# A change to a kernel

A Trainium2 kernel in raw Bass. Each change is traced through the code before it is run; then its result is given, and at the end why.

## The inputs

From the reference program:

~~~python
D_MODEL = 1024
BATCH = 1
SEQ = 256
DEPTH = 2
ATT_HEAD_DIM = D_MODEL // 16
FOX_HEADS = 4
MLSTM_HEADS = 4
MLSTM_HEAD_DIM = D_MODEL // 8
MOBA_HEADS = 4
FOX_W = FOX_HEADS * ATT_HEAD_DIM
MLSTM_W = MLSTM_HEADS * MLSTM_HEAD_DIM
MOBA_W = MOBA_HEADS * ATT_HEAD_DIM
MIX_W = FOX_W + MLSTM_W + MOBA_W
IN_SPLITS = [FOX_W, FOX_W, FOX_W, FOX_HEADS,
             MLSTM_W, MLSTM_W, MLSTM_W, MLSTM_HEADS, MLSTM_HEADS, MLSTM_W,
             MOBA_W, MOBA_W, MOBA_W]
IN_W = sum(IN_SPLITS)
ROPE_DIM = ATT_HEAD_DIM // 4
ROPE_THETA = 500000.0
Q_BLOCK = 128
MLSTM_CHUNK = 128
CONV_WIDTH = 4
MOBA_BLOCK = 256
MOBA_TOPK = 3
N_GROUPS = 4
EXPERTS_PER_GROUP = 8
N_EXPERTS = N_GROUPS * EXPERTS_PER_GROUP
EXPERT_TOPK = 2
D_EXPERT = 512
MOE_BLOCK = 128
ALPHA = (2 * DEPTH) ** 0.25
BETA = (8 * DEPTH) ** -0.25
EPS = 1e-5
kernel_name = 'hymba_fox_mlstm_moba_hmoe_deepnorm'
_drawn_inputs = setup_inputs
def setup_inputs(seed: int = 0) -> dict:
    key = jax.random.key(seed)
    ks = jax.random.split(key, 24)
    nrm = lambda k, shape, scale: jax.random.normal(k, shape, jnp.float32) * scale
    L, D = DEPTH, D_MODEL
    return {
        'x': nrm(ks[0], (BATCH, SEQ, D), 1.0),
        'positions': jnp.broadcast_to(jnp.arange(SEQ, dtype=jnp.int32)[None, :], (BATCH, SEQ)),
        'w_in': nrm(ks[1], (L, D, IN_W), D ** -0.5),
        'b_fox_f': 1.0 + nrm(ks[2], (L, FOX_HEADS), 0.1),
        'b_mlstm_i': nrm(ks[3], (L, MLSTM_HEADS), 0.1),
        'b_mlstm_f': 3.0 + nrm(ks[4], (L, MLSTM_HEADS), 0.5),
        'conv_w': nrm(ks[5], (L, CONV_WIDTH, 2 * MLSTM_W), CONV_WIDTH ** -0.5),
        'g_fox': 1.0 + nrm(ks[6], (L, FOX_W), 0.1),
        'g_mlstm': 1.0 + nrm(ks[7], (L, MLSTM_W), 0.1),
        'g_moba': 1.0 + nrm(ks[8], (L, MOBA_W), 0.1),
        'w_out': nrm(ks[9], (L, MIX_W, D), MIX_W ** -0.5 * BETA),
        'ln1_g': 1.0 + nrm(ks[10], (L, D), 0.1),
        'ln1_b': nrm(ks[11], (L, D), 0.02),
        'w_grp': nrm(ks[12], (L, D, N_GROUPS), D ** -0.5),
        'b_grp': nrm(ks[13], (L, N_GROUPS), 0.01),
        'w_exp_router': nrm(ks[14], (L, D, N_GROUPS, EXPERTS_PER_GROUP), D ** -0.5),
        'b_exp_router': nrm(ks[15], (L, N_GROUPS, EXPERTS_PER_GROUP), 0.01),
        'w_gate': nrm(ks[16], (L, N_EXPERTS, D, D_EXPERT), D ** -0.5),
        'w_up': nrm(ks[17], (L, N_EXPERTS, D, D_EXPERT), D ** -0.5),
        'w_down': nrm(ks[18], (L, N_EXPERTS, D_EXPERT, D), D_EXPERT ** -0.5 * BETA),
        'ln2_g': 1.0 + nrm(ks[19], (L, D), 0.1),
        'ln2_b': nrm(ks[20], (L, D), 0.02),
    }
def setup_inputs(seed=0):
    import zlib
    import numpy as np
    out = dict(_drawn_inputs(seed))
    spreads = {}
    factors = {'b_fox_f': 3.953, 'b_mlstm_i': 64.0, 'b_grp': 39.542, 'b_exp_router': 15.067}
    for name, (base, spread) in spreads.items():
        noise = np.random.default_rng([zlib.crc32(name.encode()), seed]).standard_normal(out[name].shape)
        drawn = base * np.exp(spread * noise) if base else spread * noise
        out[name] = jnp.asarray(drawn.astype(out[name].dtype))
    for name, factor in factors.items():
        out[name] = (out[name] * factor).astype(out[name].dtype)
    return out
~~~

## The kernel

This version passes the check below. Parts that the changes do not touch are left out, as marked.

~~~python
from contextlib import ExitStack
import math
import concourse.bass as bass
from concourse import mybir
ALU = mybir.AluOpType
ACT = mybir.ActivationFunctionType
F32 = mybir.dt.float32
BF16 = mybir.dt.bfloat16
I32 = mybir.dt.int32
AXX = mybir.AxisListType.X
P = 128
SEQ, D, DEPTH = 256, 1024, 2
TT = SEQ // P
KT = D // P
FH, FD = 4, 64
# ... lines 16 to 18 left out
NG, EG, NE, DE = 4, 8, 32, 512
FT = DE // P
SLOTS = 64
EXTRA = 8
# ... lines 23 to 36 stand in the diff
DVE_READ = [1, 2, 3, 4, 5, 6, 7, 7]
# ... lines 38 to 44 left out
        self.eng, self.sem, self.base, self.n = eng, sem, base, 0
# ... lines 46 to 58 left out
    return FH * FD + MH * MD + (j - FH) * FD
# ... lines 60 to 68 stand in the diff
    return max(j + 1 - 2 * FH, 0)
def mixer_order():
# ... lines 71 to 74 left out
    for c in range(8):
        for part in range(4):
# ... lines 77 to 80 left out
                    yield "conv", 0, tap
# ... lines 82 to 90 stand in the diff
def build(nc, A, out):
    ctx = ExitStack()
    with ctx:
        def sb(name, shape, dt=F32):
# ... lines 95 to 104 stand in the diff
        lent = ring[:, 8:10, :].rearrange("p s n -> p (s n)")
# ... lines 106 to 117 left out
        tri_incl = sb("tri_incl", [P, P])
# ... lines 119 to 122 left out
        tri65 = sb("tri65", [NE, 2 * NE + 1])
        pcol_i = sb("pcol_i", [P, 1], I32)
        pcol = sb("pcol", [P, 1])
        ones = sb("ones", [P, 1])
        ge = sb("ge", [P, 2, KT])
# ... lines 128 to 166 left out
        oh = bufr[:, 328:456].rearrange("p (i t n) -> p i t n", i=2, t=TT)
        mall = bufr[:, 200:264].rearrange("p (t n) -> p t n", t=TT)
        dd = sb("dd", [P, TT, 1])
        ex = sb("ex", [P, TT, 1])
        wgt = sb("wgt", [P, 2, TT, 1])
# ... lines 172 to 177 stand in the diff
        sel = bufr[:, 456:584].rearrange("p (i t n) -> p i t n", i=2, t=TT)
        dsort = sb("dsort", [P, 2, TT, 1])
        first = sb("first", [P, 2, TT, 1])
        beyond = sb("beyond", [P, 2, TT, 1])
        wst = sb("wst", [1, NE])
        tabx = sb("tabx", [1, EXTRA])
        tabw = sb("tabw", [1, ENTRIES + 1], I32)
# ... lines 185 to 187 left out
        total = sb("total", [1, 1])
# ... lines 189 to 194 left out
        lnp = ring[:, 0, 0:2 * D].rearrange("p (i n) -> p i n", i=2)
        v = bufb[:, :].rearrange("p (t n) -> p t n", t=TT)
# ... lines 197 to 212 stand in the diff
        w2 = bufr[:, 768:1024]
# ... lines 214 to 218 left out
        desc_i = bufc[:, 512:512 + NE].bitcast(I32)
# ... lines 220 to 227 stand in the diff
        consts_ready = sem("consts_ready")
# ... lines 229 to 237 left out
        proj = sem("proj")
# ... lines 239 to 242 left out
        rows_out, rows_in, zeroed, masks_made = sem("rows_out"), sem("rows_in"), sem("zeroed"), sem("masks_made")
# ... lines 244 to 257 left out
        masks_ready, counts, cnt_ready = sem("masks_ready"), sem("counts"), sem("cnt_ready")
        novt_ready, starts_ps, over_ps = sem("novt_ready"), sem("starts_ps"), sem("over_ps")
        dst_ready, rows_ps, rows_dve, rows_act = sem("dst_ready"), sem("rows_ps"), sem("rows_dve"), sem("rows_act")
        table_ready = sem("table_ready")
        iota_int, iota_ready = sem("iota_int"), sem("iota_ready")
        first_ready = sem("first_ready")
# ... lines 264 to 269 stand in the diff
        combined, silued, h_ready, h_tr, hT_ready = sem("combined"), sem("silued"), sem("h_ready"), sem("h_tr"), sem("hT_ready")
# ... lines 271 to 273 left out
        dve_held, act_held, pe_held, pool_held = sem("dve_held"), sem("act_held"), sem("pe_held"), sem("pool_held")
        gate_rows = nc.dram_tensor("gate_rows", (8, SEQ), F32).ap()
        block = ctx.enter_context(nc.Block())
        def bc(ap, shape):
            return ap.to_broadcast(shape)
        def slot(s, n=CH):
            return ring[:, s, 0:KT * n].rearrange("p (k n) -> p k n", k=KT)
        @block.sync
        def _(sp):
            with nc.allow_non_contiguous_dma(reason="256 positions"):
                sp.dma_start(pos_i[:, :], A["positions"][0].rearrange("(t p) -> p t", p=P)).then_inc(pos_in, 16)
            sp.dma_start(x[:, :, :], A["x"][0].rearrange("(t p) d -> p t d", p=P)).then_inc(x_in, 16)
            def load_chunk(l, c):
                s = slot(SLOT_OF[c])
                if c >= 8:
                    src = A["w_out"][l].rearrange("(k p) n -> p k n", k=KT)[:, :, (c - 8) * CH:(c - 7) * CH]
                    sp.dma_start(s[:, :, :], src).then_inc(chunk_in[c], 16)
                    return
                at = 0
                for a, b in COLS[c]:
# ... lines 294 to 395 stand in the diff
                sp.dma_start(lnp[:, i, :], A[name][DEPTH - 1:DEPTH].to_broadcast([P, D])).then_inc(ln_in, 16)
            for n, (tt, half) in enumerate(((1, 0), (1, 1), (0, 0), (0, 1))):
                cols = slice(half * CH, (half + 1) * CH)
                sp.wait_ge(x_done, n + 1)
                sp.dma_start(out[0].rearrange("(t p) d -> t p d", p=P)[tt][:, cols], x[:, tt, cols]).then_inc(out_sem, 16)
            sp.wait_ge(out_sem, 16 * 2 * TT)
        @block.gpsimd
        def _(pool):
# ... lines 404 to 434 left out
            for l in range(DEPTH):
# ... lines 436 to 460 left out
                def powers(n, of, to):
                    pool.wait_ge(var_ready, 6 * l + n + 1)
                    g.tensor_tensor(to, of, bc(mhalf[:, 0:1], of.shape) if len(of.shape) == 2 else
                                    bc(mhalf[:, :].unsqueeze(2), of.shape), ALU.pow).then_inc(rstd_ready, 1)
                def pick(r, dynamic, only=range(2)):
                    for q in only:
                        i = bass.ds(2 * dynamic + q, 1) if dynamic is not None else slice(2 * r + q, 2 * r + q + 1)
# ... lines 468 to 489 stand in the diff
                            pool.sem_inc(pool_held, 1)
                            pick(b, r + b)
                pool.wait_ge(rows_in, 16 * (l + 1))
# ... lines 493 to 516 left out
        def _(act):
# ... lines 518 to 529 left out
            for l in range(DEPTH):
# ... lines 531 to 629 left out
                def normalise(q):
                    for tt in range(TT if q == 0 or l < DEPTH - 1 else 1):
                        act.wait_ge(stats_ready, 4 * l + 2 * q + tt + 1)
                        for half in range(TT - tt):
                            last = a.activation(x[:, tt, half * CH:(half + 1) * CH], ps[2 * half + tt][:, :], ACT.Identity,
                                                bias=nmr[:, tt:tt + 1], scale=rstd[:, tt:tt + 1])
# ... lines 636 to 638 left out
                act.wait_ge(gdiff, l + 1)
# ... lines 640 to 649 stand in the diff
                done = act.value_load(tabi[0:1, DONE:DONE + 1], min_val=0, max_val=DEPTH * ENTRIES // 2)
# ... lines 651 to 665 stand in the diff
                normalise(1)
                assert st.n == ACT_LAYER_STEPS, st.n
        @block.vector
        def _(dve):
# ... lines 670 to 702 left out
            for l in range(DEPTH):
# ... lines 704 to 894 left out
                for k in range(2):
# ... lines 896 to 900 left out
                    if k == 0:
                        st(d.scalar_tensor_tensor(emk[:, :, :], oh[:, 0], -3 * BIG, emk[:, :, :], ALU.mult, ALU.add))
                d.tensor_tensor(mall[:, :, :], oh[:, 0], oh[:, 1], ALU.add).then_inc(masks_ready, 1)
# ... lines 904 to 953 stand in the diff
                st(last)
                st(d.tensor_reduce(first[:, :, :, :], sel[:, :, :, :], AXX, ALU.add))
                dve.wait_ge(gexp, l + 1)
# ... lines 957 to 973 stand in the diff
                st(d.tensor_tensor(cmp8[:, :, :], cmp8[:, :, :], bc(wst[:, :].unsqueeze(1), [1, EXTRA, NE]), ALU.mult))
# ... lines 975 to 980 left out
                d.tensor_scalar(tabf[:, PAIRS:PAIRS + 1], tabf[:, GROUPS:GROUPS + 1], float(BODY), float(FIRST + 1), ALU.mult, ALU.add)
# ... lines 982 to 987 stand in the diff
                d.tensor_copy(pcur[:, :], pcol[:, :])
# ... lines 989 to 993 left out
# ... lines 994 to 1001 stand in the diff
                    d.tensor_tensor(hid, sil, ps[5][:, :], ALU.mult).then_inc(h_ready, 1)
# ... lines 1003 to 1008 left out
                    sp_(d.tensor_scalar(pcur[:, :], pcur[:, :], float(2 * SLOTS), None, ALU.add))
# ... lines 1010 to 1015 stand in the diff
# ... lines 1016 to 1024 left out
                dve.sem_inc(dve_held, 1)
# ... lines 1026 to 1053 left out
        def _(pe):
            t = nc.tensor
            def keep_warm(bank, n, cols=CH, at=0):
                for _ in range(n):
                    t.matmul(ps[bank][:, at:at + cols], identb[:, :], bc(identb[:, 0:1], [P, cols]), start=True, stop=True)
# ... lines 1059 to 1073 left out
            for l in range(DEPTH):
# ... lines 1075 to 1190 left out
                def residual(tt):
                    for k in range(KT):
                        t.matmul(ps[2 * (k // 4) + tt][:, (k % 4) * P:(k % 4 + 1) * P], xT[:, k, tt * P:(tt + 1) * P],
                                 alpha_i[:, :], start=(k % 4 == 0), stop=False)
# ... lines 1195 to 1229 left out
                t.matmul(ps[4][0:NE, 0:P], mall[:, 1, :], bc(ones[:, :], [P, P]), start=False, stop=True).then_inc(counts, 1)
                t.matmul(ps[5][:, 0:NE], tri_incl[:, :], mall[:, 0, :], start=True, stop=True)
# ... lines 1232 to 1253 stand in the diff
                        pe.wait_ge(made, n + (l + 2))
# ... lines 1255 to 1258 left out
                def combine_last(n):
                    pe.wait_ge(wt_ready, n + l + 1)
                    for tt in range(TT):
                        for half, made in ((0, y_dve), (1, y_act)):
                            if tt == 0:
                                pe.wait_ge(made, n + l + 1)
# ... lines 1265 to 1272 stand in the diff
                            rest()
                        if copied and k % 2 == 0:
# ... lines 1275 to 1281 stand in the diff
                def turn(n):
# ... lines 1283 to 1286 left out
                def down(n, i, rest=None):
                    pe.wait_ge(hT_ready, n + 1)
                    for half in range(2):
                        if half == 1 and rest is not None:
# ... lines 1291 to 1297 stand in the diff
                def pair(gg, rr):
                    n = pe.snap(BODY * gg + (NE // 2 * l + rr))
                    i = 2 + 3 * rr
                    rows = xg[(rr + 1) % 2]
                    fine = rr == FIRST + BODY - 1
                    def landed(i, part):
                        if fine:
                            pe.wait_ge(low_in[part], gg * 32 + 32 * (l + 1))
                            return lambda: arrived(gg, i)
                        arrived(gg, i)
# ... lines 1308 to 1342 stand in the diff
                for rr in range(FIRST):
                    pair(over, rr)
                pe.wait_ge(table_ready, l + 1)
                pe.sem_inc(pe_held, 1)
# ... lines 1347 to 1355 left out
                down(n, 3 * FIRST + 2, lambda: pe.wait_ge(last_half, 32 * (l + 1)))
# ... lines 1357 to 1375 left out
~~~

## The check

Each version is built for the chip and then run in the instruction-level simulator with its race detector on. The run must end, and the outputs must be finite and agree with the reference within bounds. A version can fail by a data race, a semaphore race, a deadlock, NaN or inf, wrong values, a read of memory that it has not written, or a refusal by the build. The simulator fills memory that was never written with NaN and refuses most reads of bytes that still belong to an earlier tile.

## Change 1, to the kernel above

~~~diff
--- before.py
+++ after.py
@@ -23,14 +23,14 @@
 FIRST, BODY, UNITS = 5, 10, 5
 ENTRIES = NE + 2 * BODY
 WIDE = 2 * SEQ + SLOTS
+SEGMENTS = 2 * SEQ // P
 ALPHA = (2 * DEPTH) ** 0.25
 EPS = 1e-5
 BIG = 1e30
 CH = 512
 NCHUNK = 10
 HEADS = 2 * FH + MH
-SPARE = 2 * UNITS
-SLOT_OF = [SPARE, 5, 6, 7, 0, 1, 2, 3, 4, SPARE]
+SLOT_OF = [6, 7, 0, 1, 2, 3, 4, 5, 6, 7]
 GROUPS, DONE, PAIRS, FINAL = ENTRIES, ENTRIES + 1, ENTRIES + 2, ENTRIES + 3
 COLS = [[(0, 512)], [(512, 772), (2308, 2316)], [(2828, 3340)], [(3340, 3596)], [(772, 1284)],
         [(1284, 1796)], [(1796, 2308)], [(2316, 2828)]]
@@ -60,9 +60,6 @@
 def load_at(i):
     r, what = divmod(i, 3)
     return ((r + 1, "gate"), (r, "down"), (r + 1, "up"))[what]
-def slot_of(i, q):
-    j = 2 * i + q
-    return j if j <= SPARE else (j - 1) % (2 * UNITS)
 def soft_up_to(j):
     return min(j + 1, 2 * FH)
 def mlstm_up_to(j):
@@ -82,9 +79,9 @@
         if c == 5:
             for tap in range(CONV - 1, -1, -1):
                 yield "conv", 1, tap
-WARM_START, WARM_NORM, WARM_COPY, WARM_CHOOSE, WARM_SLOTS = 20, 24, 8, 8, 9
+WARM_START, WARM_NORM, WARM_COPY, WARM_CHOOSE, WARM_SLOTS = 20, 24, 8, 8, 2
 SOFT, MLS = soft_up_to(HEADS - 1), mlstm_up_to(HEADS - 1)
-DVE_LAYER_STEPS = 104
+DVE_LAYER_STEPS = 107
 DVE_PAIR_STEPS = 2
 ACT_LAYER_STEPS = 1
 POOL_LAYER_STEPS = 2
@@ -95,10 +92,10 @@
             return ctx.enter_context(nc.sbuf_tensor(name, shape, dt))
         def sem(name):
             return ctx.enter_context(nc.semaphore(name))
-        ring = sb("ring", [P, 2 * UNITS + 1, KT * CH])
+        ring = sb("ring", [P, 2 * UNITS, KT * CH])
         x = sb("xres", [P, TT, D])
-        xf = x[:, :, :].rearrange("p t d -> p (t d)")
         arena = sb("arena", [P, KT * WIDE])
+        own = sb("own", [P, 3072])
         bufb = sb("bufb", [P, 2048])
         bufh = sb("bufh", [P, 1024])
         bufr = sb("bufr", [P, 1024])
@@ -172,6 +169,9 @@
         dst = sb("dst", [P, 2, TT, 1])
         novt = bufb[0:NE, P:2 * P]
         cnts = bufb[0:NE, 0:P]
+        excess = bufb[0:NE, 4 * P:5 * P]
+        ranks = bufr[:, 72:136].rearrange("p (t n) -> p t n", t=TT)
+        shift_e = bufr[:, 720:752]
         starts = bufr[:, 584:681]
         delta = bufr[:, 684:716]
         dall = bufr[:, 264:328].rearrange("p (t n) -> p t n", t=TT)
@@ -197,16 +197,16 @@
         yT = bufb[:, :].rearrange("p (k t) -> p k t", k=KT)
         drow = bufb[:, 0:512].rearrange("p (k t) -> p k t", k=2)
         wrow = bufb[:, 512:1024].rearrange("p (k t) -> p k t", k=2)
-        sil = xf[:, 0:512]
-        hid = xf[:, 512:1024]
-        ym = xf[:, 1024:2048]
+        sil = own[:, 0:512]
+        hid = own[:, 512:1024]
+        ym = own[:, 1024:2048]
         iota_f = bufb[:, 1024:1536]
         iota_fi = bufb[:, 1536:2048].bitcast(I32)
         qkm = bufc[:, :].rearrange("p (c t) -> p c t", c=8)
         hot = bufh[:, 0:1024].rearrange("p (t s) -> p t s", t=TT)
         xs = arena[:, 0:KT * WIDE].rearrange("p (k s) -> p k s", k=KT)
         xg = [[piece.rearrange("p (k s) -> p k s", k=KT) for piece in two] for two in
-              ((bufb[:, 1024:1536], bufb[:, 1536:2048]), (bufh[:, 0:512], bufh[:, 512:1024]))]
+              ((bufb[:, 1024:1536], bufb[:, 1536:2048]), (own[:, 2048:2560], own[:, 2560:3072]))]
         sg = bufd[:, :].rearrange("p (t n) -> p t n", t=TT)
         hT = bufr[:, 0:512].rearrange("p (k s) -> p k s", k=FT)
         wt = bufr[:, 512:768]
@@ -220,8 +220,7 @@
         ps = [ctx.enter_context(nc.psum_tensor(f"ps{i}", [P, 512], F32)) for i in range(8)]
         x_in, pos_in = sem("x_in"), sem("pos_in")
         chunk_in = [sem(f"chunk_in{c}") for c in range(NCHUNK)]
-        expert_in = [sem(f"expert_in{u}") for u in range(2 * UNITS)]
-        spare_in, third_in = sem("spare_in"), sem("third_in")
+        expert_in = [sem(f"expert_in{u}") for u in range(UNITS)]
         par_issued = sem("par_issued")
         par_in, wr_in, ln_in, ln_unit = sem("par_in"), sem("wr_in"), sem("ln_in"), sem("ln_unit")
         inv_ready, ident_ready = sem("inv_ready"), sem("ident_ready")
@@ -264,6 +263,7 @@
         low_in = {part: sem(f"low_in_{part}") for part in ("gate", "down", "up")}
         gate_part, up_part, early_in, half_in = sem("gate_part"), sem("up_part"), sem("early_in"), sem("half_in")
         windows_ready, hot_ready, tail_zero = sem("windows_ready"), sem("hot_ready"), sem("tail_zero")
+        over_read = sem("over_read")
         gathered, xs_dve, xs_act, xg_ready = sem("gathered"), sem("xs_dve"), sem("xs_act"), sem("xg_ready")
         gate_used, up_used, down_used = sem("gate_used"), sem("up_used"), sem("down_used")
         low_used, last_half = sem("low_used"), sem("last_half")
@@ -294,102 +294,89 @@
                     src = A["w_in"][l].rearrange("(k p) n -> p k n", k=KT)[:, :, a:b]
                     sp.dma_start(s[:, :, at:at + b - a], src).then_inc(chunk_in[c], 16)
                     at += b - a
-            def weights(l, part, e):
-                rows = slice(e, e + 1) if isinstance(e, int) else bass.ds(e, 1)
-                return A["w_" + part][l].rearrange("e (p k) n -> e p (k n)", p=P)[rows].rearrange("a p n -> (a p) n")
-            def load_expert(l, i, q, part, e):
-                sp.dma_start(ring[:, slot_of(i, q), :], weights(l, part, e)).then_inc(expert_in[i % (2 * UNITS)], 16)
-            def load_unit(l, i, part, e):
+            def load_pair(l, u, part, e):
+                w = {"gate": "w_gate", "up": "w_up", "down": "w_down"}[part]
                 for q in range(2):
-                    load_expert(l, i, q, part, e[q])
-            def load_halves(l, i, part, e, low, high):
+                    rows = slice(e[q], e[q] + 1) if isinstance(e[q], int) else bass.ds(e[q], 1)
+                    src = A[w][l].rearrange("e (p k) n -> e p (k n)", p=P)[rows]
+                    sp.dma_start(ring[:, 2 * u + q, :],
+                                 src.rearrange("a p n -> (a p) n")).then_inc(expert_in[u], 16)
+            def load_halves(l, u, part, e, low, high):
                 for half, landed in ((0, low), (1, high)):
                     for q in range(2):
-                        to = ring[:, slot_of(i, q), :]
                         if part == "down":
                             src = A["w_down"][l].rearrange("e (p f) n -> e p f n", p=P)[bass.ds(e[q], 1)]
-                            sp.dma_start(to.rearrange("p (f n) -> p f n", f=FT)[:, :, half * CH:(half + 1) * CH],
+                            sp.dma_start(ring[:, 2 * u + q, :].rearrange("p (f n) -> p f n", f=FT)[:, :, half * CH:(half + 1) * CH],
                                          src.rearrange("a p f n -> (a p) f n")[:, :, half * CH:(half + 1) * CH]).then_inc(landed, 16)
                         else:
                             cols = slice(half * KT // 2 * CH, (half + 1) * KT // 2 * CH)
-                            sp.dma_start(to[:, cols], weights(l, part, e[q])[:, cols]).then_inc(landed, 16)
+                            src = A["w_" + part][l].rearrange("e (p k) n -> e p (k n)", p=P)[bass.ds(e[q], 1)]
+                            sp.dma_start(ring[:, 2 * u + q, cols], src.rearrange("a p n -> (a p) n")[:, cols]).then_inc(landed, 16)
             load_chunk(0, 0)
             load_chunk(0, 1)
             sp.wait_ge(par_issued, 1)
             done = 0
             for l in range(DEPTH):
-                for c in range(0 if l else 2, 9):
+                for c in range(0 if l else 2, 8):
                     if l > 0:
-                        used, n = ((up_used, done_but_1), (up_used, done_but_1), (up_used, done_but_1), (gate_used, done),
-                                   (down_used, done_but_1), (up_used, done), (up_used, done), (down_used, done), (down_used, done))[c]
+                        used, n = ((up_used, done_but_1), (down_used, done_but_1), (up_used, done), (down_used, done))[c // 2]
                         sp.wait_ge(used, n)
                     load_chunk(l, c)
                 sp.wait_ge(gT_ready, l + 1)
                 sp.dma_start(gate_rows, gT).then_inc(rows_out, 16)
                 sp.wait_ge(rows_out, 16 * (l + 1))
                 sp.dma_start(rowsb, gate_rows.unsqueeze(0).to_broadcast([P, 8, SEQ])).then_inc(rows_in, 16)
-                load_chunk(l, 9)
-                for n, i, part, e in ((4, 3, "down", (0, 1)), (6, 0, "gate", (0, 1)), (8, 1, "up", (0, 1))):
-                    sp.wait_ge(proj, NCHUNK * l + n)
-                    load_unit(l, i, part, e)
+                for c in (8, 9):
+                    load_chunk(l, c)
+                for u, (part, e) in enumerate((("gate", (0, 1)), ("up", (0, 1)), ("gate", (2, 3)))):
+                    sp.wait_ge(proj, NCHUNK * l + 2 * u + 4)
+                    load_pair(l, u, part, e)
                 sp.wait_ge(squared, 9 * (l + 1))
                 sp.wait_ge(pv_done, HEADS * (l + 1))
-                load_unit(l, 4, "up", (2, 3))
-                sp.wait_ge(proj, NCHUNK * l + 9)
-                load_unit(l, 2, "gate", (2, 3))
+                load_pair(l, 4, "up", (2, 3))
                 sp.wait_ge(proj, NCHUNK * l + 10)
-                sp.dma_start(ring[:, SPARE, :], weights(l, "gate", 4)).then_inc(spare_in, 16)
-                def used_by(i):
-                    if i < 2:
-                        return (gate_used, up_used)[i], 0
-                    r, part = load_at(i - 2)
-                    return {"gate": gate_used, "up": up_used, "down": down_used}[part], r
-                def freed_by(i, q):
-                    j = 2 * i + q
-                    return (j - SPARE if j > 2 * SPARE else j - SPARE - 1) // 2
+                load_pair(l, 3, "down", (0, 1))
                 def load_next(i, r0=None):
-                    r, part = load_at(i - 2)
+                    r, part = load_at(i)
                     e = (2 * r, 2 * r + 1)
+                    old, freed = load_at(i - UNITS)
+                    n = done + old + 1
                     if r0 is not None:
                         e = [sp.value_load(tabi[0:1, bass.ds(2 * r0 + 2 * r + q, 1)], min_val=0, max_val=NE - 1)
                              for q in range(2)]
-                    for q in range(2):
-                        used, old = used_by(freed_by(i, q))
-                        n = done + old + 1
-                        sp.wait_ge(used, n if r0 is None else n + r0)
-                        if i < 3 * (FIRST + BODY) - 1:
-                            load_expert(l, i, q, part, e[q])
-                    if i >= 3 * (FIRST + BODY) - 1:
-                        load_halves(l, i, part, e, low_in[part], expert_in[i % (2 * UNITS)])
-                def load_pieces(loads, pieces, part_free, used):
-                    for at, (k0, k1) in enumerate(pieces):
-                        last = at == len(pieces) - 1
+                        n = n + r0
+                    sp.wait_ge({"gate": gate_used, "up": up_used, "down": down_used}[freed], n)
+                    if i < 3 * (FIRST + BODY - 1):
+                        load_pair(l, (i + 2) % UNITS, part, e)
+                    else:
+                        load_halves(l, (i + 2) % UNITS, part, e, low_in[part], expert_in[(i + 2) % UNITS])
+                def load_pieces(i, pieces, part_free, used, part_in):
+                    r, part = load_at(i)
+                    u = (i + 2) % UNITS
+                    for j, (k0, k1) in enumerate(pieces):
+                        last = k1 == KT
                         if last:
                             sp.wait_ge(used, done + 1)
                         else:
-                            sp.wait_ge(part_free, (len(pieces) - 1) * l + at + 1)
-                        cols = slice(k0 * CH, k1 * CH)
-                        for i, q, part_in, full in loads:
-                            r, part = load_at(i - 2)
-                            sp.dma_start(ring[:, slot_of(i, q), cols], weights(l, part, 2 * r + q)[:, cols]).then_inc(
-                                expert_in[i] if last else part_in, full if last else 16)
-                load_pieces(((5, 1, early_in, 32), (6, 0, half_in, 16)), ((0, 1), (1, 2), (2, 4), (4, 8)), gate_part, gate_used)
-                load_pieces(((6, 1, half_in, 16), (7, 0, third_in, 16)), ((0, 4), (4, 8)), up_part, up_used)
-                r, part = load_at(7 - 2)
-                sp.wait_ge(gate_used, done + 2)
-                load_expert(l, 7, 1, part, 2 * r + 1)
-                for i in range(8, 3 * FIRST + 2):
+                            sp.wait_ge(part_free, (len(pieces) - 1) * l + j + 1)
+                        for q in range(2):
+                            src = A["w_" + part][l].rearrange("e (p k) n -> e p (k n)", p=P)[2 * r + q]
+                            sp.dma_start(ring[:, 2 * u + q, k0 * CH:k1 * CH], src[:, k0 * CH:k1 * CH]).then_inc(
+                                expert_in[u] if last else part_in, 16)
+                load_pieces(3, ((0, 1), (1, 2), (2, 4), (4, 8)), gate_part, gate_used, early_in)
+                load_pieces(4, ((0, 4), (4, 8)), up_part, up_used, half_in)
+                for i in range(5, 3 * FIRST):
                     load_next(i)
                 sp.wait_ge(table_ready, l + 1)
                 groups = sp.value_load(tabi[0:1, GROUPS:GROUPS + 1], min_val=1, max_val=2)
                 with sp.Fori(0, groups) as i:
                     r0 = sp.snap(BODY * i)
-                    for i in range(3 * FIRST + 2, 3 * (FIRST + BODY) + 2):
+                    for i in range(3 * FIRST, 3 * (FIRST + BODY)):
                         load_next(i, r0)
                 final = sp.value_load(tabi[0:1, FINAL:FINAL + 1], min_val=FIRST + BODY - 1, max_val=FIRST + 2 * BODY - 1)
                 e = [sp.value_load(tabi[0:1, bass.ds(2 * final + (2 + q), 1)], min_val=0, max_val=NE - 1) for q in range(2)]
                 sp.wait_ge(down_used, done + final)
-                load_halves(l, 3 * FIRST + 2, "down", e, expert_in[7], last_half)
+                load_halves(l, 2, "down", e, expert_in[2], last_half)
                 done_but_1, done = sp.snap(done + final + 1), sp.snap(done + final + 2)
             sp.wait_ge(down_used, done_but_1)
             for i, name in enumerate(("ln2_g", "ln2_b")):
@@ -468,22 +455,31 @@
                         at = pool.value_load(tabw[0:1, i], min_val=0, max_val=2 * SEQ)
                         last = g.tensor_copy(xg[r % 2][q], xs[:, :, bass.ds(at, SLOTS)])
                     last.then_inc(xg_ready, 1)
+                def segment_in(s):
+                    pool.wait_ge(xs_dve, SEGMENTS * KT // 2 * l + KT // 2 * (s + 1))
+                    pool.wait_ge(xs_act, SEGMENTS * KT // 2 * l + KT // 2 * (s + 1))
                 def pick_rows():
                     pool.wait_ge(windows_ready, l + 1)
                     pool.wait_ge(tail_zero, l + 1)
                     pool.sem_inc(pool_held, 1)
                     at = pool.value_load(tabw[0:1, 1:2], min_val=0, max_val=2 * SEQ)
                     for k in range(0, KT, 2):
-                        pool.wait_ge(xs_dve, KT // 2 * l + k // 2 + 1)
-                        pool.wait_ge(xs_act, KT // 2 * l + k // 2 + 1)
+                        pool.wait_ge(xs_dve, SEGMENTS * KT // 2 * l + k // 2 + 1)
+                        pool.wait_ge(xs_act, SEGMENTS * KT // 2 * l + k // 2 + 1)
                         g.tensor_copy(xg[0][1][:, k:k + 2, :], xs[:, k:k + 2, bass.ds(at, SLOTS)]).then_inc(first_ready, 1)
                     pool.sem_inc(xg_ready, 1)
+                    segment_in(1)
                     pick(1, None)
                     pool.wait_ge(table_ready, l + 1)
                     pool.sem_inc(pool_held, 1)
                     groups = pool.value_load(tabi[0:1, GROUPS:GROUPS + 1], min_val=1, max_val=2)
                     done = pool.value_load(tabi[0:1, DONE:DONE + 1], min_val=0, max_val=DEPTH * ENTRIES // 2)
-                    with pool.Fori(0, FIRST * groups + 2) as i:
+                    for b in range(2):
+                        segment_in(b + 2)
+                        pool.wait_ge(up_used, done + (b + 1))
+                        pool.sem_inc(pool_held, 1)
+                        pick(b + 2, None)
+                    with pool.Fori(1, FIRST * groups + 2) as i:
                         r = pool.snap(2 * i + 2)
                         for b in range(2):
                             pool.wait_ge(up_used, done + 2 * i + (b + 1))
@@ -640,10 +636,13 @@
                 a.activation(e4[:, :, :], d4[:, :, :], ACT.Exp).then_inc(gexp, 1)
                 act.wait_ge(vdiff, l + 1)
                 a.activation(ex[:, :, :], dd[:, :, :], ACT.Exp).then_inc(vexp, 1)
-                for k in range(1, KT, 2):
-                    act.wait_ge(gathered, KT * l + k + 1)
-                    a.activation(xs[:, k, 0:2 * SEQ], ps[4 + k % 4][:, :], ACT.Identity, bias=ge[:, 1, k:k + 1],
-                                 scale=ge[:, 0, k:k + 1]).then_inc(xs_act, 1)
+                def rows_in(s):
+                    for b in range(2):
+                        act.wait_ge(gathered, 2 * SEGMENTS * l + 2 * s + b + 1)
+                        for k in (4 * b + 1, 4 * b + 3):
+                            a.activation(xs[:, k, s * P:(s + 1) * P], ps[6 + b][:, k % 4 * P:(k % 4 + 1) * P], ACT.Identity,
+                                         bias=ge[:, 1, k:k + 1], scale=ge[:, 0, k:k + 1]).then_inc(xs_act, 1)
+                rows_in(0)
                 act.wait_ge(table_ready, l + 1)
                 act.sem_inc(act_held, 1)
                 pairs = act.value_load(tabi[0:1, PAIRS:PAIRS + 1], min_val=NE // 2, max_val=ENTRIES // 2)
@@ -651,15 +650,20 @@
                 first_pair = act.snap(done + 1)
                 act.wait_ge(gate_used, first_pair)
                 a.activation(sil, ps[4][:, :], ACT.Silu).then_inc(silued, 1)
+                rows_in(1)
                 act.wait_ge(rows_ps, 2 * l + 2)
                 a.activation(wrow.rearrange("p k t -> p (k t)"), ps[7][:, :], ACT.Copy).then_inc(rows_act, 1)
-                with act.Fori(0, pairs - 1) as i:
-                    n = act.snap(done + i)
+                def pair(n):
                     act.wait_ge(gate_used, n + 2)
                     act.wait_ge(h_ready, n + 1)
                     a.activation(sil, ps[4][:, :], ACT.Silu).then_inc(silued, 1)
                     act.wait_ge(down_used, n + 1)
                     a.activation(ym[:, CH:2 * CH], ps[7][:, :], ACT.Copy).then_inc(y_act, 1)
+                for i in range(2):
+                    pair(act.snap(done + i))
+                    rows_in(2 + i)
+                with act.Fori(2, pairs - 1) as i:
+                    pair(act.snap(done + i))
                 end = act.snap(done + pairs)
                 act.wait_ge(down_used, end)
                 a.activation(ym[:, CH:2 * CH], ps[7][:, :], ACT.Copy).then_inc(y_act, 1)
@@ -904,50 +908,58 @@
                 d.tensor_tensor(dd[:, :, :], v12[:, 1], v12[:, 0], ALU.subtract).then_inc(vdiff, 1)
                 dve.wait_ge(counts, 2 * l + 1)
                 cnt = ps[4][0:NE, 0:P]
-                d.tensor_copy(cnts[:, :], cnt).then_inc(cnt_ready, 1)
-                st(d.tensor_scalar(novt[:, :], cnt, float(SLOTS), None, ALU.is_gt))
-                st(d.scalar_tensor_tensor(novt[:, :], cnt, 2.0 * SLOTS, novt[:, :], ALU.is_gt, ALU.add))
-                d.scalar_tensor_tensor(novt[:, :], cnt, 3.0 * SLOTS, novt[:, :], ALU.is_gt, ALU.add).then_inc(novt_ready, 1)
+                d.tensor_scalar(cnts[:, :], cnt, float(SLOTS), None, ALU.min)
+                d.tensor_scalar(excess[:, :], cnt, -float(SLOTS), 0.0, ALU.add, ALU.max).then_inc(cnt_ready, 1)
+                dve.wait_ge(counts, 2 * l + 2)
+                d.tensor_copy(ranks[:, :, :], ps[5][:, 0:TT * NE].rearrange("p (t e) -> p t e", t=TT))
                 dve.wait_ge(starts_ps, l + 1)
-                rank = ps[5][:, 0:TT * NE].rearrange("p (t e) -> p t e", t=TT)
-                def by_choice(of):
-                    return of.unsqueeze(1).unsqueeze(1).to_broadcast([P, 2, TT, NE])
-                d.tensor_copy(tabw[:, ENTRIES:ENTRIES + 1], total[:, :])
-                d.tensor_copy(tabw[:, 0:NE], ps[6][0:1, 0:NE]).then_inc(windows_ready, 1)
                 st(d.tensor_copy(starts[:, 0:NE], ps[6][:, 0:NE]))
-                st(d.tensor_tensor(dall[:, :, :], rank, bc(starts[:, 0:NE].unsqueeze(1), [P, TT, NE]), ALU.add))
+                st(d.scalar_tensor_tensor(shift_e[:, :], ps[6][:, NE:2 * NE], -float(SLOTS), starts[:, 0:NE], ALU.add, ALU.subtract))
+                st(d.scalar_tensor_tensor(dall[:, :, :], ranks[:, :, :], float(SLOTS), bc(shift_e[:, :].unsqueeze(1), [P, TT, NE]),
+                                          ALU.is_gt, ALU.mult))
+                st(d.tensor_tensor(dall[:, :, :], ps[5][:, TT * NE:2 * TT * NE].rearrange("p (t e) -> p t e", t=TT), dall[:, :, :],
+                                   ALU.add))
                 for k in range(2):
                     last = d.tensor_tensor(sel[:, k], oh[:, k], dall[:, :, :], ALU.mult)
                 st(last)
                 st(d.tensor_reduce(dsort[:, :, :, :], sel[:, :, :, :], AXX, ALU.add))
+                dve.wait_ge(iota_ready, l + 1)
+                for cols in (slice(0, P), slice(P, 2 * SEQ)):
+                    for tt in range(TT):
+                        last = d.tensor_scalar(hot[:, tt, cols], iota_f[:, cols], dsort[:, 0, tt, :], None, ALU.is_equal)
+                    st(last)
+                    for tt in range(TT):
+                        last = d.scalar_tensor_tensor(hot[:, tt, cols], iota_f[:, cols], dsort[:, 1, tt, :], hot[:, tt, cols],
+                                                      ALU.is_equal, ALU.add)
+                    last.then_inc(hot_ready, 1)
+                    if cols.start == 0:
+                        d.tensor_copy(tabw[:, ENTRIES:ENTRIES + 1], total[:, :])
+                        d.tensor_copy(tabw[:, 0:NE], starts[0:1, 0:NE]).then_inc(windows_ready, 1)
+                        st(d.tensor_scalar(novt[:, :], cnt, float(SLOTS), None, ALU.is_gt))
+                        st(d.scalar_tensor_tensor(novt[:, :], cnt, 2.0 * SLOTS, novt[:, :], ALU.is_gt, ALU.add))
+                        d.scalar_tensor_tensor(novt[:, :], cnt, 3.0 * SLOTS, novt[:, :], ALU.is_gt, ALU.add).then_inc(novt_ready, 1)
+                def rows_in(s, only=range(2)):
+                    for b in only:
+                        dve.wait_ge(gathered, 2 * SEGMENTS * l + 2 * s + b + 1)
+                        for k in (4 * b, 4 * b + 2):
+                            d.tensor_scalar(xs[:, k, s * P:(s + 1) * P], ps[6 + b][:, k % 4 * P:(k % 4 + 1) * P], ge[:, 0, k:k + 1],
+                                            ge[:, 1, k:k + 1], ALU.mult, ALU.add).then_inc(xs_dve, 1)
+                rows_in(0, (0,))
+                for k in range(2):
+                    last = d.tensor_tensor(sel[:, k], oh[:, k], ranks[:, :, :], ALU.mult)
+                st(last)
+                st(d.tensor_reduce(dst[:, :, :, :], sel[:, :, :, :], AXX, ALU.add))
+                rows_in(0, (1,))
                 dve.wait_ge(over_ps, l + 1)
-                d.tensor_copy(starts[:, NE:3 * NE + 1], ps[7][:, 0:2 * NE + 1])
-                dve.wait_ge(iota_ready, l + 1)
-                for tt in range(TT):
-                    last = d.tensor_scalar(hot[:, tt, :], iota_f[:, :], dsort[:, 0, tt, :], None, ALU.is_equal)
-                st(last)
-                for tt in range(TT):
-                    last = d.scalar_tensor_tensor(hot[:, tt, :], iota_f[:, :], dsort[:, 1, tt, :], hot[:, tt, :],
-                                                  ALU.is_equal, ALU.add)
-                last.then_inc(hot_ready, 1)
-                def rows_in(k):
-                    dve.wait_ge(gathered, KT * l + k + 1)
-                    d.tensor_scalar(xs[:, k, 0:2 * SEQ], ps[4 + k % 4][:, :], ge[:, 0, k:k + 1], ge[:, 1, k:k + 1],
-                                    ALU.mult, ALU.add).then_inc(xs_dve, 1)
+                d.tensor_copy(starts[:, NE:3 * NE + 1], ps[5][:, 2 * TT * NE:2 * TT * NE + 2 * NE + 1]).then_inc(over_read, 1)
+                dve.wait_ge(over_read, l + 1)
                 st(d.tensor_scalar(delta[:, :], starts[:, NE:2 * NE], float(NE - 1), float(SLOTS), ALU.add, ALU.mult))
                 st(d.tensor_tensor(delta[:, :], delta[:, :], base_e[:, :], ALU.subtract))
-                for k in range(2):
-                    last = d.tensor_tensor(sel[:, k], oh[:, k], bc(starts[:, 0:NE].unsqueeze(1), [P, TT, NE]), ALU.mult)
-                st(last)
-                st(d.tensor_reduce(first[:, :, :, :], sel[:, :, :, :], AXX, ALU.add))
-                rows_in(0)
-                st(d.tensor_tensor(dst[:, :, :, :], dsort[:, :, :, :], first[:, :, :, :], ALU.subtract))
                 for k in range(2):
                     last = d.tensor_tensor(sel[:, k], oh[:, k], bc(delta[:, :].unsqueeze(1), [P, TT, NE]), ALU.mult)
                 st(last)
                 st(d.tensor_reduce(beyond[:, :, :, :], sel[:, :, :, :], AXX, ALU.add))
                 st(d.scalar_tensor_tensor(beyond[:, :, :, :], dst[:, :, :, :], float(SLOTS + 1), beyond[:, :, :, :], ALU.is_ge, ALU.mult))
-                rows_in(2)
                 st(d.tensor_tensor(dst[:, :, :, :], dst[:, :, :, :], beyond[:, :, :, :], ALU.add))
                 for k in range(2):
                     last = d.tensor_tensor(sel[:, k], oh[:, k], bc(base_e[:, :].unsqueeze(1), [P, TT, NE]), ALU.mult)
@@ -957,17 +969,16 @@
                 st(d.tensor_reduce(s4[:, :, :], e4[:, :, :], AXX, ALU.add))
                 dve.wait_ge(vexp, l + 1)
                 st(d.tensor_scalar(r1[:, :, :], ex[:, :, :], 1.0, None, ALU.add))
-                rows_in(4)
                 st(d.tensor_tensor(s4[:, :, :], s4[:, :, :], r1[:, :, :], ALU.mult))
                 st(d.reciprocal(wgt[:, 0], s4[:, :, :]))
                 st(d.tensor_tensor(wgt[:, 1], wgt[:, 0], ex[:, :, :], ALU.mult))
                 d.tensor_tensor(dst[:, :, :, :], dst[:, :, :, :], first[:, :, :, :], ALU.add).then_inc(dst_ready, 1)
-                rows_in(6)
                 st(d.tensor_tensor(cmp8[:, :, :], bc(starts[0:1, 2 * NE:3 * NE].unsqueeze(1), [1, EXTRA, NE]),
                                    bc(iota_e[0:1, 0:EXTRA].unsqueeze(2), [1, EXTRA, NE]), ALU.is_le))
                 st(d.tensor_reduce(tabf[:, NE:NE + EXTRA], cmp8[:, :, :], AXX, ALU.add))
                 st(d.tensor_scalar(tabf[:, NE:NE + EXTRA], tabf[:, NE:NE + EXTRA], float(NE - 1), None, ALU.min))
-                st(d.scalar_tensor_tensor(wst[:, :], starts[0:1, NE:2 * NE], -float(SLOTS), starts[0:1, 0:NE], ALU.mult, ALU.add))
+                st(d.tensor_tensor(wst[:, :], shift_e[0:1, :], starts[0:1, 0:NE], ALU.add))
+                st(d.scalar_tensor_tensor(wst[:, :], starts[0:1, NE:2 * NE], -float(SLOTS), wst[:, :], ALU.mult, ALU.add))
                 for b in range(EXTRA):
                     last = d.tensor_scalar(cmp8[:, b, :], iota_e[0:1, :], tabf[:, NE + b:NE + b + 1], None, ALU.is_equal)
                 st(last)
@@ -982,6 +993,7 @@
                 st(d.tensor_scalar(tabf[:, FINAL:FINAL + 1], tabf[:, GROUPS:GROUPS + 1], float(BODY), float(FIRST - 1), ALU.mult, ALU.add))
                 d.scalar_tensor_tensor(total[:, :], tabf[:, GROUPS:GROUPS + 1], -1.0, total[:, :], ALU.add, ALU.add)
                 d.tensor_copy(tabi[:, 0:FINAL + 1], tabf[:, 0:FINAL + 1]).then_inc(table_ready, 1)
+                rows_in(1)
                 dve.sem_inc(wt_ready, 1)
                 dve.sem_inc(y_dve, 1)
                 dve.sem_inc(y_act, 1)
@@ -994,8 +1006,7 @@
                 dve.sem_inc(dve_held, 1)
                 pairs = dve.value_load(tabi[0:1, PAIRS:PAIRS + 1], min_val=NE // 2, max_val=ENTRIES // 2)
                 done = dve.value_load(tabi[0:1, DONE:DONE + 1], min_val=0, max_val=DEPTH * ENTRIES // 2)
-                with dve.Fori(0, pairs) as i:
-                    n = dve.snap(done + i)
+                def pair(n):
                     sp_ = Steps(dve, dve_pair, n * DVE_PAIR_STEPS)
                     dve.wait_ge(up_used, n + 1)
                     dve.wait_ge(silued, n + 1)
@@ -1010,6 +1021,11 @@
                     dve.wait_ge(low_used, n + 1)
                     d.tensor_copy(ym[:, 0:CH], ps[6][:, :]).then_inc(y_dve, 1)
                     assert sp_.n == DVE_PAIR_STEPS, sp_.n
+                for i in range(2):
+                    pair(dve.snap(done + i))
+                    rows_in(2 + i)
+                with dve.Fori(2, pairs) as i:
+                    pair(dve.snap(done + i))
                 def moments(tt, half):
                     dve.wait_ge(acc_done, 4 * l + 2 * tt + half + 1)
                     return d.bn_stats(bns[:, tt, half, :], ps[2 * half + tt][:, :])
@@ -1232,22 +1248,30 @@
                 t.matmul(ps[5][:, NE:2 * NE], tri_incl[:, :], mall[:, 1, :], start=True, stop=False)
                 t.matmul(ps[5][:, NE:2 * NE], bc(ones[:, :], [P, P]), mall[:, 0, :], start=False, stop=True).then_inc(counts, 1)
                 pe.wait_ge(cnt_ready, l + 1)
-                t.matmul(ps[6][:, 0:NE], cnts[:, :], tri65[:, 0:NE], start=True, stop=True).then_inc(starts_ps, 1)
+                t.matmul(ps[6][:, 0:NE], cnts[:, :], tri65[:, 0:NE], start=True, stop=True)
+                t.matmul(ps[6][:, NE:2 * NE], excess[:, :], tri65[:, 0:NE], start=True, stop=False)
+                t.matmul(ps[6][:, NE:2 * NE], cnts[:, :], bc(tri65[:, 2 * NE:2 * NE + 1], [NE, NE]), start=False, stop=True)
+                t.matmul(ps[5][:, 2 * NE:3 * NE], tri_incl[:, :], mall[:, 0, :], start=True, stop=False)
+                t.matmul(ps[5][:, 2 * NE:3 * NE], cnts[:, :], tri65[:, 0:NE], start=False, stop=True)
+                t.matmul(ps[5][:, 3 * NE:4 * NE], tri_incl[:, :], mall[:, 1, :], start=True, stop=False)
+                t.matmul(ps[5][:, 3 * NE:4 * NE], bc(ones[:, :], [P, P]), mall[:, 0, :], start=False, stop=False)
+                t.matmul(ps[5][:, 3 * NE:4 * NE], cnts[:, :], tri65[:, 0:NE], start=False, stop=True).then_inc(starts_ps, 1)
+                residual(1)
+                keep_warm(7, WARM_SLOTS)
+                def gather(s):
+                    pe.wait_ge(hot_ready, 2 * l + (1 if s == 0 else 2))
+                    for k in range(KT):
+                        for tt in range(TT):
+                            last = t.matmul(ps[6 + k // 4][:, k % 4 * P:(k % 4 + 1) * P], x[:, tt, k:D:KT],
+                                            hot[:, tt, s * P:(s + 1) * P], start=(tt == 0), stop=(tt == TT - 1))
+                        if k % 4 == 3:
+                            last.then_inc(gathered, 1)
+                gather(0)
                 pe.wait_ge(novt_ready, l + 1)
-                t.matmul(ps[7][:, 0:2 * NE + 1], novt[:, :], tri65[:, :], start=True, stop=True).then_inc(over_ps, 1)
-                residual(1)
-                keep_warm(4, WARM_SLOTS)
+                t.matmul(ps[5][:, 4 * NE:6 * NE + 1], novt[:, :], tri65[:, :], start=True, stop=True).then_inc(over_ps, 1)
                 pe.wait_ge(windows_ready, l + 1)
                 pe.sem_inc(pe_held, 1)
                 over = pe.value_load(tabw[0:1, ENTRIES:ENTRIES + 1], min_val=0, max_val=DEPTH)
-                pe.wait_ge(hot_ready, l + 1)
-                for k in range(KT):
-                    if k >= 4:
-                        pe.wait_ge((xs_dve, xs_act)[k % 2], KT // 2 * l + k // 2 - 1)
-                    for tt in range(TT):
-                        last = t.matmul(ps[4 + k % 4][:, :], x[:, tt, k:D:KT], hot[:, tt, :],
-                                        start=(tt == 0), stop=(tt == TT - 1))
-                    last.then_inc(gathered, 1)
                 def add_rows(n):
                     pe.wait_ge(wt_ready, n + (l + 2))
                     for half, made in ((0, y_dve), (1, y_act)):
@@ -1265,8 +1289,7 @@
                             t.matmul(ps[2 * half + tt][:, :], wt[:, tt * P:(tt + 1) * P], ym[:, half * CH:(half + 1) * CH],
                                      start=False, stop=True).then_inc(acc_done, 1)
                 def arrived(gg, i):
-                    s, turns = i % (2 * UNITS), i // (2 * UNITS)
-                    pe.wait_ge(expert_in[s], gg * 96 + 32 * (turns + 1 + l * (4 + (s < 8))))
+                    pe.wait_ge(expert_in[i % UNITS], gg * 192 + 32 * (i // UNITS + 1 + l * (9 + (i % UNITS < 3))))
                 def spread(bank, i, rows, copied=False, freed=(), part=None, rest=None):
                     for k in range(KT):
                         if rest is not None and k == KT // 2:
@@ -1275,7 +1298,7 @@
                             pe.wait_ge(first_ready, KT // 2 * l + k // 2 + 1)
                         for q in range(2):
                             last = t.matmul(ps[bank][64 * q:64 * q + 64, :], rows[q][:, k, 0:SLOTS],
-                                            slot(slot_of(i, q))[:, k, :], start=(k == 0), stop=(k == KT - 1))
+                                            slot(2 * (i % UNITS) + q)[:, k, :], start=(k == 0), stop=(k == KT - 1))
                         if k in freed:
                             last.then_inc(part, 1)
                     return last
@@ -1291,7 +1314,7 @@
                             rest()
                         for f in range(FT):
                             for q in range(2):
-                                w = ring[:, slot_of(i, q), :].rearrange("p (f n) -> p f n", f=FT)
+                                w = ring[:, 2 * (i % UNITS) + q, :].rearrange("p (f n) -> p f n", f=FT)
                                 last = t.matmul(ps[6 + half][64 * q:64 * q + 64, :], hT[:, f, 64 * q:64 * q + 64],
                                                 w[:, f, half * CH:(half + 1) * CH], start=(f == 0), stop=(f == FT - 1))
                         last.then_inc((low_used, down_used)[half], 1)
@@ -1308,35 +1331,39 @@
                         return None
                     rest = landed(i, "gate")
                     if rr == 1:
-                        pe.wait_ge(spare_in, 16 * (l + 1))
-                        pe.wait_ge(early_in, 48 * (l + 1))
+                        pe.wait_ge(early_in, 96 * (l + 1))
                     pe.wait_ge(xg_ready, n + 2)
                     pe.wait_ge(silued, n + 1)
                     spread(4, i, rows, rest=rest).then_inc(gate_used, 1)
                     turn(n)
                     rest = landed(i + 1, "down")
                     if rr == 1:
-                        pe.wait_ge(half_in, 64 * (l + 1))
+                        pe.wait_ge(half_in, 32 * (l + 1))
                     down(n, i + 1, rest)
                     add_rows(n)
+                    if rr < 2:
+                        gather(2 + rr)
                     rest = landed(i + 2, "up")
-                    if rr == 1:
-                        pe.wait_ge(third_in, 16 * (l + 1))
                     spread(5, i + 2, rows, rest=rest).then_inc(up_used, 1)
                 first_rows = [xs, xg[0][1]]
                 pe.sem_inc(combined, 1)
                 arrived(over, 0)
-                pe.wait_ge(xs_dve, KT // 2 * l + 3)
                 spread(4, 0, first_rows, True, (0, 1, 3), gate_part).then_inc(gate_used, 1)
+                for made in (xs_dve, xs_act):
+                    pe.wait_ge(made, SEGMENTS * KT // 2 * l + KT // 2)
+                gather(1)
+                pe.wait_ge(over_read, l + 1)
+                arrived(over, 1)
+                spread(5, 1, first_rows, freed=(3,), part=up_part).then_inc(up_used, 1)
                 pe.wait_ge(dst_ready, l + 1)
+                for made in (xs_dve, xs_act):
+                    pe.wait_ge(made, SEGMENTS * KT // 2 * l + KT)
                 for bank, col in ((6, dst), (7, wgt)):
                     for k in range(2):
                         for tt in range(TT):
                             last = t.matmul(ps[bank][:, k * SEQ + tt * P:k * SEQ + (tt + 1) * P], bc(col[:, k, tt, :], [P, P]),
                                             ident[:, :], start=True, stop=True)
                     last.then_inc(rows_ps, 1)
-                arrived(over, 1)
-                spread(5, 1, first_rows, freed=(3,), part=up_part).then_inc(up_used, 1)
                 pe.wait_ge(rows_dve, l + 1)
                 pe.wait_ge(rows_act, l + 1)
                 pe.sem_inc(pe_held, 1)
~~~

### Trace

1. Hunks in order.
   - Constants: `SEGMENTS` = 4; `SPARE` and `slot_of` go; `SLOT_OF` is remapped; `WARM_SLOTS` is 2; `DVE_LAYER_STEPS` goes 104 to 107.
   - Buffers: `ring` goes from 11 to 10 slots; new `own`, `excess`, `ranks`, `shift_e`; `sil`, `hid`, `ym` and `xg[1]` move into `own`.
   - Semaphores: 5 `expert_in`; `spare_in` and `third_in` go; `over_read` is new.
   - SP: loads by unit of two slots.
   - Pool: `segment_in`, with the picks for pairs 2 and 3 peeled.
   - ACT and DVE: `rows_in(s)` per 128-column segment, two pairs peeled, a new placement of rows.
   - PE: new matmuls in `ps[5]` and `ps[6]`, `gather(s)` in `ps[6]` and `ps[7]`, new counts.

2. Space: `ring` loses 4096*4 = 16384 bytes per partition and `own` adds 3072*4 = 12288, so the total falls by 4096. No space fault arises here.

3. Are ring slots reused too soon? Load `i` goes to unit `(i + 2) % UNITS`, and consumption index `i + 2` reads `(i + 2) % UNITS`.
   - Load 3 is gate 2 in unit 0, freed by gate 0. Load 5 is down 2... correction: `load_at(5)` is `(2, "up")`, index 7, unit 2, freed by `load_at(0)` = gate 1 with `gate_used` done+2, which is index 2.
   - A middle load, 20, goes to unit 2, freed by `load_at(15)`, gate 6.
   - The last, index 47, is unit 2, after index 42 = down 13; `sp.wait_ge(down_used, done + final)` with final 14 covers it.
   - Layer 1: unit 3 last held index 43, up 14 (count 15, `done_but_1`); unit 0 index 45, down 14 (15); unit 1 index 46, up 15 (16, `done`); unit 2 index 47. These match the tuple.

4. Do the `expert_in` counts agree? Indices 0..47 give units 0, 1, 2 ten loads and units 3, 4 nine, which is `9 + (i % UNITS < 3)`. An extra group adds 30 loads, six per unit, 192. `early_in` receives 3*2*16 = 96 and `half_in` 32, as awaited. `low_in` receives 32 per group. The counts hold.

5. Chunks 8 and 9 now overwrite slots 6 and 7, which held chunks 0 and 1, after `gT_ready`. The lines tying `gT_ready` to the end of chunk 1's projection are left out. Units 0, 1, 2 wait for `proj` 4, 6, 8, matching chunks 2..7 in slots 0..5; unit 3 waits for 10.

6. Arithmetic of placement. `cnts` = min(count, 64), `excess` = max(count-64, 0). `shift_e` = (total of minima + excess prefix) - 64 - starts, so a row of rank above 64 lands at total + prefix + rank - 64. `wst` adds the starts back, giving an excess window base less 64, the same offset convention as before. `dst` is now the rank itself, equal to the old `dsort - first`. The all-ones reading of the last `tri65` column rests on a left-out fill, consistent with its use as a total.

7. Step count: the old affected `st` calls are novt 2, starts 1, dall 1, sel 1, dsort 1, hot 1, delta 2, sel 1, first 1, dst 1, wst 1 = 13. The new ones are starts 1, shift 1, dall 2, sel 1, dsort 1, hot 2, novt 2, sel 1, dst 1, delta 2, wst 2 = 16. 104 + 3 = 107.

8. Are segments present before Pool picks? Expert 1's window ends by 128 (segment 0). Experts 2 and 3 end by 256, after `segment_in(1)`. Pair 2's end by 384 and pair 3's by 512, after `segment_in(2)` and `(3)`. The loop starting at 1 resumes at r = 4. Each segment adds 4 to each `xs_` semaphore, 16 per layer.

9. Can `down(1)` overwrite `ps[6]` and `ps[7]` while ACT still runs `rows_in(2)`? `silued` 2 comes before that read, so it does not help. PE's pair 1 waits `pe.wait_ge(xg_ready, n + 2)` = 3; the third increment is `pick(2)`, behind `segment_in(2)`, which waits for `xs_act`. Pair 2 waits for 4, behind `segment_in(3)`. This closes.

10. Deadlock: DVE's `rows_in(1)` needs `gather(1)`, which needs segment 0 and `spread(4, 0, ...)`, both ahead. `gather(2)` needs `y_dve` and `y_act` of pair 0, made before the two `rows_in(2)`. The novt work precedes the second half of `hot`, and PE issues `gather(0)` before waiting on it. No cycle appears.

11. `hot` stays in `bufh` through `gather(3)` because `xg[1]` moved to `own`; `x` survives because `sil`, `hid` and `ym` moved. `def rows_in` in ACT hides the semaphore of that name; whether ACT's left-out lines use it is not visible.

12. Banks: `ranks` is copied from `ps[5]` after `.then_inc(cnt_ready, 1)`. PE, released by `cnt_ready`, writes three small products to `ps[6]`, then `t.matmul(ps[5][:, 2 * NE:3 * NE], ...)`. Does anything hold PE until the copy ends? The next DVE semaphore PE awaits is `hot_ready`, after the five `ps[5]` matmuls. So a DVE read and TensorE writes in bank 5, all quadrants, are unordered, though the columns are disjoint (0:64 against 64:128). The Trainium skill's PSUM page says such a pair collides whichever columns it touches, and should be guarded by bank and quadrant.

13. `rows_in` on ACT reads `ps[6 + b]` for k = 4b+1, 4b+3; on DVE for 4b, 4b+2. Both wait for the same `gathered` value and nothing orders one after the other. Formerly `ps[4 + k % 4]` kept even k in banks 4 and 6 and odd k in 5 and 7. The same PSUM page counts ScalarE reading with VectorE reading one bank as a collision. This repeats for four segments and two layers.

14. Other bank handovers: `over_ps` writes `ps[5]` after `novt_ready`, past the `dall` read; `spread(5, 1, ...)` waits for `over_read`; `gather(1)` and the row matmuls wait on both `xs_` counts. These are ordered.

15. Weighing: addressing, counts and lifetimes hold on the printed lines. Two bank conflicts remain; the unordered bank 5 read against TensorE writes is met first, and the shared reads of banks 6 and 7 follow. Disjoint columns mean the values would survive if only overlapping bytes were compared, which leaves real doubt. The forecast is a PSUM bank conflict.

Verdict before the run: it fails with a data race (chance of passing: 46 in 100).

### Result

The version failed with a data race.

~~~text
PsumBankConflict: PSUM bank conflict (core 0): DVE READ(ps5) and the earlier PE WRITE(ps5) both use PSUM bank 5, partitions 0-31, and nothing orders them: the earlier instruction is PE instruction #478 and engine DVE is only synchronized with PE instructions through #471.
Prior Instruction I-5879 :  PE Matmult out=[dt.float32@ps5_set+96:[[512, 128], [1, 32]]] in=[dt.float32@bufr_set+200:[[1024, 128], [1, 32]], dt.float32@ones_set:[[1, 128], [0, 128]]] start_tensor_calc=False stop_tensor_calc=False tile_size=(128, 128) tile_position=(0, 0) 
Current Instruction I-4368 : DVE TensorCopy wait:S[counts]>=2 out=[dt.float32@bufr_set+72:[[1024, 128], [1, 64]]] in=[dt.float32@ps5_set:[[512, 128], [1, 64]]] 
~~~

## Trying a fix

Steps 12 and 13. `TensorCopy`, I-4368, reads `ps5` columns 0 to 63 after `S[counts]>=2`; PE's I-5879 writes 32 columns from `ps5_set+96`, released by `cnt_ready`, which is incremented before that copy. The copy must carry `cnt_ready`. Step 13's reads need one reader per bank.

~~~diff
--- before.py
+++ after.py
@@ -639,7 +639,7 @@
                 def rows_in(s):
                     for b in range(2):
-                        act.wait_ge(gathered, 2 * SEGMENTS * l + 2 * s + b + 1)
+                        act.wait_ge(gathered, 2 * SEGMENTS * l + 2 * s + 2)
                         for k in (4 * b + 1, 4 * b + 3):
-                            a.activation(xs[:, k, s * P:(s + 1) * P], ps[6 + b][:, k % 4 * P:(k % 4 + 1) * P], ACT.Identity,
+                            a.activation(xs[:, k, s * P:(s + 1) * P], ps[7][:, k // 2 * P:(k // 2 + 1) * P], ACT.Identity,
                                          bias=ge[:, 1, k:k + 1], scale=ge[:, 0, k:k + 1]).then_inc(xs_act, 1)
                 rows_in(0)
@@ -910,7 +910,7 @@
                 cnt = ps[4][0:NE, 0:P]
                 d.tensor_scalar(cnts[:, :], cnt, float(SLOTS), None, ALU.min)
-                d.tensor_scalar(excess[:, :], cnt, -float(SLOTS), 0.0, ALU.add, ALU.max).then_inc(cnt_ready, 1)
+                d.tensor_scalar(excess[:, :], cnt, -float(SLOTS), 0.0, ALU.add, ALU.max)
                 dve.wait_ge(counts, 2 * l + 2)
-                d.tensor_copy(ranks[:, :, :], ps[5][:, 0:TT * NE].rearrange("p (t e) -> p t e", t=TT))
+                d.tensor_copy(ranks[:, :, :], ps[5][:, 0:TT * NE].rearrange("p (t e) -> p t e", t=TT)).then_inc(cnt_ready, 1)
                 dve.wait_ge(starts_ps, l + 1)
                 st(d.tensor_copy(starts[:, 0:NE], ps[6][:, 0:NE]))
@@ -941,7 +941,7 @@
                 def rows_in(s, only=range(2)):
                     for b in only:
-                        dve.wait_ge(gathered, 2 * SEGMENTS * l + 2 * s + b + 1)
+                        dve.wait_ge(gathered, 2 * SEGMENTS * l + 2 * s + 1)
                         for k in (4 * b, 4 * b + 2):
-                            d.tensor_scalar(xs[:, k, s * P:(s + 1) * P], ps[6 + b][:, k % 4 * P:(k % 4 + 1) * P], ge[:, 0, k:k + 1],
+                            d.tensor_scalar(xs[:, k, s * P:(s + 1) * P], ps[6][:, k // 2 * P:(k // 2 + 1) * P], ge[:, 0, k:k + 1],
                                             ge[:, 1, k:k + 1], ALU.mult, ALU.add).then_inc(xs_dve, 1)
                 rows_in(0, (0,))
@@ -1261,9 +1261,9 @@
                 def gather(s):
                     pe.wait_ge(hot_ready, 2 * l + (1 if s == 0 else 2))
-                    for k in range(KT):
+                    for k in (*range(0, KT, 2), *range(1, KT, 2)):
                         for tt in range(TT):
-                            last = t.matmul(ps[6 + k // 4][:, k % 4 * P:(k % 4 + 1) * P], x[:, tt, k:D:KT],
+                            last = t.matmul(ps[6 + k % 2][:, k // 2 * P:(k // 2 + 1) * P], x[:, tt, k:D:KT],
                                             hot[:, tt, s * P:(s + 1) * P], start=(tt == 0), stop=(tt == TT - 1))
-                        if k % 4 == 3:
+                        if k >= KT - 2:
                             last.then_inc(gathered, 1)
                 gather(0)
~~~

PE now writes `ps[5]` again only after the ranks copy. `gather` fills bank 6 with even k, increments `gathered`, then fills bank 7 with odd k; DVE reads only bank 6 and ACT only bank 7. Each `gather` still adds two, and `xs_dve` and `xs_act` still add four per segment in rising k. No step count moves. The main risk is a fault in left-out lines, such as the reuse of slots 6 and 7, that the first stop hid. Chance of passing: 64 in 100.

The patched version passed the check.

The pass confirms that both mends together satisfy the check; the patched version was not run on a chip. No run made the `cnt_ready` mend without the bank split, so no run shows that the check needs the split. The patch cures the fault. It gives up overlap: the `ps[6]` products now wait for the ranks copy, and ACT waits for all eight blocks of a segment before its first read. A separate semaphore before the first new `ps[5]` product would also serve. The reads of step 13 did not strictly need one reader per bank: a wait that orders the ACT and DVE reads of a bank would serve too.

## Why change 1 failed

The Trainium skill's PSUM page gives the rule: two engines in one bank and quadrant at once collide at any column. Before the change PE's next writes to `ps[5]` were the gather's, for k = 1 and 5 in `ps[4 + k % 4]`, behind `hot_ready`, which DVE raises after its read of the ranks.

A chip is harmed too when the two overlap: that page reports an error and mostly wrong data for the reader.

The trace in hindsight. Step 12 decided it and holds. The load counts, the step total of 107, the window ends and the `xg_ready` values all recompute.

Step 13 named a second fault, ACT and DVE both reading `ps[6 + b]`. The run stopped before it, so no run showed it, but the code has no order between those reads. The patched version does not have it: in `rows_in` DVE reads only `ps[6]` and ACT only `ps[7]`.

The doubt in step 15 is settled: for two engines in PSUM the checker compares bank and quadrant, not bytes. Steps 5, 6 and 11 rested on left-out lines; the patched version, which leaves those parts as they were, passed the check.

To carry over. When a change adds matmuls into a PSUM bank that another engine still reads, or splits one bank's columns between VectorE and ScalarE, look for a wait per bank and quadrant; disjoint columns do not make the accesses safe.
